# A change to a kernel

A Trainium2 kernel in raw Bass. Each change is traced through the code before it is run; then its result is given, and at the end why.

## The inputs

From the reference program:

~~~python
D_MODEL = 1024
BATCH = 1
SEQ = 2048
DEPTH = 1
DEC_BATCH = 8
DEC_SEQ = 8
PAST_LEN = 4096
PAGE_SIZE = 128
SSM_WIDTH = D_MODEL // 2
SSM_GROUP = 16
N_SSM_GROUPS = SSM_WIDTH // SSM_GROUP
SSM_STATE = 64
ATTN_WIDTH = D_MODEL - SSM_WIDTH
HEAD_DIM = 64
N_HEADS = ATTN_WIDTH // HEAD_DIM
N_KV_HEADS = 2
GQA = N_HEADS // N_KV_HEADS
KV_WIDTH = N_KV_HEADS * HEAD_DIM
IN_WIDTH = SSM_WIDTH + ATTN_WIDTH + 2 * KV_WIDTH
WINDOW = 128
BLOCK = 128
NUM_BUCKETS = 32
MAX_DISTANCE = 128
N_EXPERT_GROUPS = 4
EXPERTS_PER_GROUP = 4
N_EXPERTS = N_EXPERT_GROUPS * EXPERTS_PER_GROUP
TOP_K = 2
D_EXPERT = 256
N_MOD = 6
EPS = 1e-6
NEG_INF = -1e30
kernel_name = "hymba_s5_swa_sink_hmoe_decode_step"
~~~

The reference program's inputs, by name, type and shape:

~~~text
x_prompt: float32 [1, 2048, 1024]
x_sample: float32 [8, 8, 1024]
cache_k: float32 [1, 8, 128, 2, 64]
cache_v: float32 [1, 8, 128, 2, 64]
state_ssm_re: float32 [1, 8, 32, 64]
state_ssm_im: float32 [1, 8, 32, 64]
c_prompt: float32 [1, 1024]
c_sample: float32 [8, 1024]
rel_bias_table: float32 [32, 8]
w_ada: float32 [1, 1024, 6144]
b_ada: float32 [1, 6144]
g_pre_mix: float32 [1, 1024]
g_post_mix: float32 [1, 1024]
g_pre_ffn: float32 [1, 1024]
g_post_ffn: float32 [1, 1024]
w_in: float32 [1, 1024, 1280]
ssm_lam_re: float32 [1, 32, 64]
ssm_lam_im: float32 [1, 32, 64]
ssm_log_dt: float32 [1, 32]
ssm_b_re: float32 [1, 32, 64, 16]
ssm_b_im: float32 [1, 32, 64, 16]
ssm_c_re: float32 [1, 32, 16, 64]
ssm_c_im: float32 [1, 32, 16, 64]
ssm_d: float32 [1, 512]
w_glu: float32 [1, 512, 512]
b_glu: float32 [1, 512]
attn_sinks: float32 [1, 8]
g_ssm_out: float32 [1, 512]
g_attn_out: float32 [1, 512]
w_out: float32 [1, 1024, 1024]
w_group_router: float32 [1, 1024, 4]
b_group_router: float32 [1, 4]
w_expert_router: float32 [1, 1024, 4, 4]
b_expert_router: float32 [1, 4, 4]
w_exp_gate: float32 [1, 16, 1024, 256]
w_exp_up: float32 [1, 16, 1024, 256]
w_exp_down: float32 [1, 16, 256, 1024]
~~~

## The kernel

This version passes the check below. Parts that the changes do not touch are left out, as marked.

~~~python
import math
from contextlib import ExitStack
import numpy as np
import concourse.bass as bass
from concourse import mybir
F32 = mybir.dt.float32
F32R = mybir.dt.float32r
BF16 = mybir.dt.bfloat16
I32 = mybir.dt.int32
U32 = mybir.dt.uint32
ALU = mybir.AluOpType
ACT = mybir.ActivationFunctionType
AX = mybir.AxisListType
P = 128
D = 1024
KD = D // P
# ... lines 17 to 30 left out
WIN = 128
NBUCKET = 32
NH, NKV, GQ = 8, 2, 4
NE, EPG, NEG_ = 16, 4, 4
# ... lines 35 to 37 left out
class Semaphores:
# ... lines 39 to 42 left out
    def get(self, name):
        self.held.append(self.nc.alloc_semaphore(name=name))
# ... lines 45 to 58 left out
    def sb(self, name, shape, dt=F32):
        return self.stack.enter_context(self.nc.sbuf_tensor(f"{self.tag}_{name}", shape, dt))
# ... lines 61 to 66 left out
class Routing:
    def place(self, nc, area, at):
        self.area, self.at = area, at
# ... lines 70 to 75 left out
    def constants(self, s):
        self.first_gu = [s.sem(f"first_gu{e}") for e in range(NSL)]
        self.x2_stored, self.hn_stored = s.sem("x2_stored"), s.sem("hn_stored")
        self.rc, self.before = (s.stack.enter_context(s.nc.sbuf_tensor(f"route_{n}", [P, w], F32, side="right")) for n, w in (("rc", RCW), ("before", P)))
# ... lines 80 to 85 left out
class Steps:
    def __init__(self, eng, sem):
        self.eng, self.sem, self.base, self.n = eng, sem, 0, 0
    def then(self, ins):
        ins.then_inc(self.sem, 1)
        self.n += 1
        self.eng.wait_ge(self.sem, self.base + self.n)
    def mark(self, ins):
        ins.then_inc(self.sem, 1)
        self.n += 1
# ... lines 96 to 124 left out
def front(nc, T, top, cT):
    with Stage(nc, top, "fr") as s:
# ... lines 127 to 149 left out
        ident, junk = s.sb("ident", [P, P]), s.sb("junk", [P, D], BF16)
# ... lines 151 to 164 left out
        ps_t, ps_m, ps_x = s.ps("ps_t", [P, 2, 512]), s.ps("ps_m", [P, 3, 512]), s.ps("ps_x", [P, 3, 512])
# ... lines 166 to 176 left out
        squared, meaned, rooted, rstd_ready = (s.sem(n) for n in ("squared", "meaned", "rooted", "rstd"))
        hn_ready, t_done, moved_a, moved_v = s.sem("hn_ready"), s.sem("t_done"), s.sem("moved_a"), s.sem("moved_v")
        mm_done, out_a, out_v = s.sem("mm_done"), s.sem("out_a"), s.sem("out_v")
        reduced, sins, step, pstep, e_ready, singles = (s.sem(n) for n in ("reduced", "sins", "step", "pstep", "e_ready", "singles"))
# ... lines 181 to 276 left out
        def _(pool):
# ... lines 278 to 284 left out
            for h in range(2):
                at = 64 + 32 * h
# ... lines 287 to 536 left out
        def _(dve):
# ... lines 538 to 540 left out
            def ts(out, a, s1, s2, o1, o2):
                then(vec.tensor_scalar(out, a, s1, s2, o1, o2))
            def tt(out, a, b, op):
                then(vec.tensor_tensor(out, a, b, op))
# ... lines 545 to 568 left out
            def move(t):
                for h in range(2):
                    part = slice(4 * h, 4 * h + 4)
# ... lines 572 to 823 left out
        self.tab, self.neg, self.hot = s.sb("tab", [NBUCKET + 1, NH]), s.sb("neg", [NBUCKET + 1, COPIES, NH]), s.sb("hot", [NBUCKET + 1, BW])
# ... lines 825 to 849 left out
        sb = held.sb
        self.ident, self.sink, self.bias = sb("ident", [P, P]), sb("sink", [P, NH]), sb("bias", [P, NH, 2 * WIN])
# ... lines 852 to 872 left out
        sb = s.sb
# ... lines 874 to 892 left out
        for r, part in enumerate(("re", "im")):
# ... lines 894 to 901 left out
def s5(nc, T, top, cT, first, proj_stored):
    with Stage(nc, top, "s5") as s:
        ident, swap = first.ident, s.sb("swap", [P, P])
# ... lines 905 to 921 left out
        states, y_done, yT_ready, y_flipped, y_out = (s.sem(n) for n in ("states", "y_done", "yT_ready", "y_flipped", "y_out"))
        turned, added, g_ready, a_ready, b_ready, h_ready = (s.sem(n) for n in ("turned", "added", "g_ready", "a_ready", "b_ready", "h_ready"))
# ... lines 924 to 996 left out
        def _(act):
            C = nc.scalar.activation
# ... lines 999 to 1191 left out
RG = 32
PIECES = 4
class MixingWeights:
    def __init__(self, held, plan):
        sb = held.sb
# ... lines 1197 to 1199 left out
        at = -(-held.nc.sbuf_base // 32) * 32
# ... lines 1201 to 1209 left out
        sb = held.sb
        self.y, self.at, self.z2 = sb("y", [P, 2, SW]), sb("at", [P, 2, AW]), sb("z2", [P, 2, SW])
# ... lines 1212 to 1258 left out
        sb = s.sb
# ... lines 1260 to 1263 left out
def attention(nc, T, top, mw, first, early, staging):
# ... lines 1265 to 1267 left out
    with Stage(nc, top, "at") as s:
        ident, bias, sink, qk = first.ident, first.bias, first.sink, first.qk
# ... lines 1270 to 1283 left out
        ps_s, ps_q, ps_t, ps_o = s.ps("ps_s", [P, 4, 512]), s.ps("ps_q", [P, 512]), s.ps("ps_t", [P, 2, 512]), s.ps("ps_o", [P, 512])
# ... lines 1285 to 1422 left out
        def _(dve):
# ... lines 1424 to 1431 left out
            def minima(p, half):
# ... lines 1433 to 1443 left out
                else:
                    k0 = WIN * blocks_of(ORDER[p])[0]
                    dve.wait_ge(sunk, 1)
                    for h in HEADS[half]:
                        at = h % 2 * 2 * WIN
# ... lines 1449 to 1518 left out
        def _(pe):
# ... lines 1520 to 1550 left out
            def scores(p, half):
# ... lines 1552 to 1562 left out
                else:
                    t = ORDER[p]
                    k0 = WIN * blocks_of(t)[0]
                    for g in range(2):
                        for kv in range(NKV):
                            rows, h = slice(kv * HD, (kv + 1) * HD), kv * GQ + 2 * half + g
                            at = g * 2 * WIN
# ... lines 1570 to 1572 left out
            def turn(p, half):
# ... lines 1574 to 1583 left out
                else:
                    for n, h in enumerate(HEADS[half]):
                        for k in blocks_of(ORDER[p]):
                            at = (n % 2 * 2 + k) * P
# ... lines 1588 to 1645 left out
def mixing(nc, T, top, m, lg, plan, ident):
    with Stage(nc, top, "mx") as s:
        w_rt, b_glu, g_s, g_a, mod = m.w_rt, m.b_glu, m.g_s, m.g_a, m.mod
        y, at, x = m.y, m.at, s.sb("x", [P, 2, D])
# ... lines 1650 to 1659 left out
        ps_t, ps_g, ps_m, ps_z = s.ps("ps_t", [P, 2, 512]), s.ps("ps_g", [P, 512]), s.ps("ps_m", [P, 2, D]), s.ps("ps_z", [P, 512])
# ... lines 1661 to 1663 left out
        S = {n: s.sem(n) for n in names}
        blk = s.block()
        HALF = NPT // 2
        LAST = NT - 1
# ... lines 1668 to 1673 left out
        def run(eng, step, pairs=HALF - 1):
# ... lines 1675 to 1749 left out
        def _(pool):
            nc.gpsimd.memset(half[:, :], -0.5).then_inc(S["halved"], 1)
            pool.wait_ge(S["halved"], 1)
            def power(u, src, col, n, scales, part, ready):
                pool.wait_ge(S[src], u.t + 1)
                pool.sem_inc(S["passed"], 1)
                a = st[:, u.par, :]
                for m, c in enumerate(scales):
                    last = nc.gpsimd.tensor_scalar(a[:, col + m:col + m + 1], a[:, col + m:col + m + 1], c, EPS, ALU.mult, ALU.add)
                    last.then_inc(S[part], 1)
                pool.wait_ge(S[part], u.t * len(scales) + len(scales))
# ... lines 1761 to 1775 left out
        def _(act):
# ... lines 1777 to 1783 left out
            def square_attn(u):
                A(j4[:, :], at[:, u.par, :], ACT.Square, accum_out=st[:, u.par, 5:6]).then_inc(S["ss5"], 1)
# ... lines 1786 to 1832 left out
            for n in ("sq_ready", "th1_ready"):
                act.sem_inc(S[n], 2)
# ... lines 1835 to 1842 left out
            end = Tile(0, LAST)
            act.dma_start(x2v[:, LAST:LAST + 1, :], x[:, end.par, :].unsqueeze(1)).then_inc(plan.x2_stored, 16)
            act.wait_ge(S["hn_ready"], NT)
            act.dma_start(hnv[:, LAST:LAST + 1, :], hn[:, end.par, :].unsqueeze(1)).then_inc(plan.hn_stored, 16)
# ... lines 1847 to 1850 left out
        def _(dve):
# ... lines 1852 to 1860 left out
            def move_z(u, hi=zT[:, :, :], lo=z_lo[:, :, :]):
                dve.wait_ge(S["z_hi"], u.t + 1)
                vec.tensor_tensor(lo, ps_z[:, :].rearrange("p (k n) -> p k n", k=4), hi.bitcast(F32), ALU.subtract).then_inc(S["z_moved"], 1)
            def move_h(u):
                for h in range(2):
                    part = slice(4 * h, 4 * h + 4)
                    dve.wait_ge(S["h_moved_a"], u.t * 2 + h + 1)
                    vec.tensor_tensor(h_lo[:, part, :], ps_t[:, h, :].rearrange("p (k n) -> p k n", k=4), hT[:, part, :].bitcast(F32),
                                      ALU.subtract).then_inc(S["h_moved_v"], 1)
# ... lines 1870 to 1876 left out
            def norms(u):
                dve.wait_ge(S["r34"], u.t + 1)
                vec.scalar_tensor_tensor(hc[:, u.par, 0:SW], o4[:, :], st[:, u.par, 6:7], g_s[:, :], ALU.mult, ALU.mult)
                vec.scalar_tensor_tensor(hc[:, u.par, SW:], at[:, u.par, :], st[:, u.par, 7:8], g_a[:, :], ALU.mult, ALU.mult).then_inc(S["hc_ready"], 1)
# ... lines 1881 to 1928 left out
            for n, k in (("z_ready", 1), ("glu_used", 1), ("mix_used", 2), ("lg_used", 1), ("g_step", 2), ("w_ready", 2)):
                dve.sem_inc(S[n], k)
# ... lines 1931 to 1952 left out
        def _(pe):
# ... lines 1954 to 1992 left out
            def route(u):
# ... lines 1994 to 1996 left out
                for k in range(KD):
                    at = k % 4 * RG
# ... lines 1999 to 2026 left out
            end = Tile(0, LAST)
# ... lines 2028 to 2037 left out
NWHOLE, NPAIR = 38, 5
# ... lines 2039 to 2041 left out
NSL = 3
# ... lines 2043 to 2054 left out
MAGIC_R = 12582912.0
RC = {}
# ... lines 2057 to 2072 left out
def moe(nc, T, top, lg, plan_in):
    E16 = [P, NT, NE]
    with Stage(nc, top, "ex") as s:
        rc, before = plan_in.rc, plan_in.before
# ... lines 2077 to 2079 left out
        wd_hi, ident = s.sb("wd_hi", [P, 2, D], F32R), s.sb("ident", [P, P])
        own = lambda name, at, shape, dt=F32: nc.alloc_sbuf_tensor_at(f"ex_{name}", shape, dt, offset=at)
        at = -(-nc.sbuf_base // 32) * 32
        x_lo_odd = s.sb("x_lo_odd", [P, KD, P], F32R)
        before_h, ones_h, A = own("before_h", at, [P, P], BF16), own("ones_h", at + 256, [P, P], BF16), own("A", at + 512, E16, BF16)
        f17 = {n: own(n, at + 1088 + k * 96, [P, NT]) for k, n in enumerate(("mg", "gp", "m1", "m2", "e2", "den", "top1"))}
        f68 = {n: own(n, at + 1760 + k * 288, [P, NT, 4]) for k, n in enumerate(("ohg", "eq", "ex", "sel", "tmp", "oh1", "oh2"))}
        plan_in.fence(s)
        s.sb("gap", [P, 16])
        nt, end, begin = s.sb("nt", [P, NE]), s.sb("end", [P, NE]), s.sb("begin", [P, NE])
        sd, st_, sp_ = (s.sb(n, [P, 2 * NT]) for n in ("sd", "stau", "srow"))
        tail = s.sb("tail", [P, NT, 4])
# ... lines 2092 to 2098 stand in the diff
        wgu, wd = plan_in.wgu, plan_in.wd
        x, at_xT = s.sb("x", [P, U, D + 4]), -(-nc.sbuf_base // 32) * 32
        xT = [s.sb(f"xT{n}", [P, KD, P], F32R) for n in range(2)]
        xT_whole = [own(f"xT_whole{n}", at_xT + n * KD * P * 4, [P, KD, P]) for n in range(2)]
        at_x_lo = -(-nc.sbuf_base // 32) * 32
# ... lines 2104 to 2108 left out
        wd_lo, a_hi, a_lo = (s.sb(n, [P, 2, k], F32R) for n, k in (("wd_lo", D), ("a_hi", P), ("a_lo", P)))
        wd_spare = [own("wd_spare0", at_wd_hi, [P, 2, D]), own("wd_spare1", at_row5, [P, 2, D])]
        aT = own("aT", at_row5 + 2 * D * 4, [P, 2, P])
        at_lo = -(-nc.sbuf_base // 32) * 32
        w_lo = s.sb("w_lo", [P, 2, KD * 2 * DE], F32R)
# ... lines 2114 to 2120 stand in the diff
        cmp_h = o_all[0:1, 0:2 * NHALF * NE].rearrange("p (a h e) -> p a h e", a=2, e=NE)
        hits = [o_all[:, a:a + (NT * NTILE + 1) // 2].bitcast(BF16)[:, 0:NT * NTILE].rearrange("p (t n) -> p t n", n=NTILE) for a in (6 * TE, 2 * TE)]
        sumt, slot = o_all[:, 4 * TE:5 * TE].rearrange("p (e t) -> p e t", t=NT), o_all[:, 5 * TE:6 * TE].rearrange("p (t e) -> p t e", e=NE)
        ps_t, ps_h, ps_a, ps_o = s.ps("ps_t", [P, 2, 512]), s.ps("ps_h", [P, 2, 512]), s.ps("ps_a", [P, 512]), s.ps("ps_o", [P, D])
        G2 = wd[:, 4 * D:6 * D].rearrange("p (n d) -> p n d", d=D)
        spare_hi, spare_lo = (nc.alloc_sbuf_tensor_at(f"ex_spare{n}", [P, 8, D], F32, offset=at) for n, at in enumerate((at_hi, at_lo)))
        x2_first, row5 = own("x2_first", at_x_lo, [P, D]), own("row5", at_row5, [P, 768])
        x2_of = lambda t: x2_first[:, :] if t < 1 else spare_hi[:, t - 1, :] if t < 5 else spare_lo[:, t - 5, :] if t < 9 else wgu[:, (t - 9) * D:(t - 8) * D]
        w5 = lambda k: wd[:, k * D:(k + 1) * D] if k < 6 else w5_rest[:, k - 6, :]
        bias5, gain5, c5 = row5[:, 0:256], row5[:, 256:512], row5[:, 512:768].rearrange("p (k n) -> p k n", k=KD)
        norm, eps = s.sb("norm", [P, NT, 3]), s.sb("eps", [P, 1])
# ... lines 2132 to 2138 stand in the diff
        C = {n: rc[:, a:a + w] for n, (a, w) in RC.items()}
        half = lambda n: slice(0, NT) if n == 0 else slice(NT, 2 * NT)
        blk = s.block()
        for n in range(U):
# ... lines 2143 to 2149 left out
        for e in range(NSL):
# ... lines 2151 to 2156 left out
        LAST = NT - 1
# ... lines 2158 to 2172 left out
        def _(sp):
            w_row5 = T["w_ada"][0, :, 5 * D:6 * D].rearrange("(k p) n -> p k n", p=P)
            sp.sem_inc(S["gu", 0], 32)
            sp.sem_inc(S["d", 0], 16)
            sp.dma_start(ident[:, :], T["ident"]).then_inc(S["ident_in"], 16)
            sp.dma_start(wd[:, :].rearrange("p (k n) -> p k n", n=D), w_row5[:, 0:6, :]).then_inc(S["w5_in"], 16)
            sp.dma_start(c5, T["cT"].rearrange("p (k n) -> p k n", k=KD)).then_inc(S["w5_in"], 16)
            plan_in.load_first(sp, T, range(NSL - 1, NSL))
            sp.wait_ge(plan_in.hn_stored, 16)
            sp.dma_start(w5_rest[:, :, :], w_row5[:, 6:8, :]).then_inc(S["w5_in"], 16)
            sp.wait_ge(S["mm5"], 1)
            for e in range(NSL):
                sp.dma_start(d_slots[:, e, :, :], dv[:, e, :, :]).then_inc(S["first_d", e], 16)
            def store_row5():
                sp.wait_ge(S["row5"], 1)
                for a in range(4):
                    sp.dma_start(T["mods"][:, 5, a * 256:(a + 1) * 256], bias5[32 * a:32 * a + NRW, :]).then_inc(S["out5"], 16)
            sp.wait_ge(S["planned"], 1)
            def expert(t):
                e = sp.value_load(plan[0:1, 0, bass.ds(t, 1)], min_val=0, max_val=NE - 1)
                fresh = sp.value_load(plan[0:1, 1, bass.ds(t, 1)], min_val=0, max_val=1)
                return e, fresh, sp.value_load(plan[0:1, 2, bass.ds(t, 1)], min_val=0, max_val=NSL - 1)
            def gate_up_weights(t, n):
                e, fresh, slot = expert(t)
                sp.wait_ge(S["w_split"], t * PARTS + PARTS)
                for half, view in enumerate((gv, uv)):
                    sp.dma_start(gu_slots[:, bass.ds(slot, 1), half, :], view[:, bass.ds(e, 1), :], cond=fresh).then_inc(S["gu", n], 16)
            def down_weights(t, n):
                e, fresh, slot = expert(t)
                sp.wait_ge(S["d_done"], t + 1)
                sp.dma_start(d_slots[:, bass.ds(slot, 1), :, :], dv[:, bass.ds(e, 1), :, :], cond=fresh).then_inc(S["d", n], 16)
# ... lines 2204 to 2224 left out
            def half_gate_up(step, side):
                ring = GU_RING[side]
                e, there = half_expert(step, side, side == 0 and 1 <= step < ring)
                if step >= ring:
                    sp.wait_ge(S["gu_done"], NWHOLE + step - ring + 1)
                elif side or step == 0:
                    sp.wait_ge(S["w_split"], (NWHOLE + NSL) * PARTS)
                else:
                    sp.wait_ge(S["gu_done"], NWHOLE - 1 if step < 3 else NWHOLE)
                for half, view in enumerate((gv, uv)):
                    sp.dma_start(gu_of(step, side)[:, half, :].unsqueeze(1), view[:, bass.ds(e, 1), :], **there).then_inc(S["half_gu", side, step % ring], 16)
            def half_down(step, side):
                ring = D_RING[side]
                e, there = half_expert(step, side, side == 0 and 1 <= step < ring)
                if step >= ring:
                    sp.wait_ge(S["d_done"], NSL + NWHOLE + step - ring + 1)
                elif side or step == 0:
                    sp.wait_ge(S["d_split"], 2 * NWHOLE)
                else:
                    sp.wait_ge(S["d_done"], NSL + NWHOLE)
                sp.dma_start(d_of(step, side).unsqueeze(1), dv[:, bass.ds(e, 1), :, :], **there).then_inc(S["half_d", side, step % ring], 16)
            def load_x2_past(step, tiles):
                sp.wait_ge(S["gu_done"], NWHOLE + step + 1)
# ... lines 2248 to 2253 left out
            sp.wait_ge(S["halved"], 1)
# ... lines 2255 to 2285 left out
            sp.wait_ge(S["d_done"], NSL + NTILE)
            sp.wait_ge(S["out5"], 4 * 16)
            sp.dma_start(G2[:, 0, :], mod_row(T, 5)).then_inc(S["G2_in"], 16)
            sp.wait_ge(S["st_even"], (EVEN + 1) * 16)
            sp.wait_ge(S["st_odd"], (ODD + 1) * 16)
            for t in range(NT):
                load_f(t)
                if t == 8:
                    for b in range(DB):
                        sp.dma_start(G2[b * DT:(b + 1) * DT, 1, :], mod_row(T, 5, 1 + b, DT)).then_inc(S["G2_samples"], 16)
            sp.wait_ge(S["y_out"], NT * 16)
        @blk.gpsimd
        def _(pool):
            pool.dma_start(free[0:16, 0:2], T["rconst"][0:16, 0:2]).then_inc(S["st_even"], 16)
            pool.dma_start(free[0:16, 2:4], T["rconst"][0:16, 2:4]).then_inc(S["st_odd"], 16)
            nc.gpsimd.memset(row5[:, 0:512], 0.0).then_inc(S["cleared5"], 1)
            pool.wait_ge(S["cleared5"], 1)
            for a in range(4):
# ... lines 2304 to 2309 stand in the diff
            chain = Steps(pool, S["weighed"])
            def weigh(t):
                n = t % U
                pool.wait_ge(S["x", n], (t // U + 1) * 16)
                chain.then(nc.gpsimd.tensor_scalar(eq2[:, :], x[:, n, D + 2:], C["place"][:, t:t + 1], None, ALU.is_equal))
                chain.then(nc.gpsimd.tensor_tensor(wt2[:, :], eq2[:, :], x[:, n, D:D + 2], ALU.mult))
                nc.gpsimd.tensor_tensor(wt[:, n:n + 1], wt2[:, 0:1], wt2[:, 1:2], ALU.add).then_inc(S["wt_ready"], 1)
            def gather(t):
                pool.indirect_dma_start(x[:, t % U, :], None, T["hn2"], bass.IndirectOffsetOnAxis(rows[:, t:t + 1], 0)).then_inc(S["x", t % U], 16)
            def store(t):
# ... lines 2320 to 2322 left out
                pool.indirect_dma_start(T["acc"], bass.IndirectOffsetOnAxis(to[:, t:t + 1], 0), o[:, t % 2, :], None, compute_op=ALU.add).then_inc(sem("st", t % 2), 16)
            def refill(t):
                pool.wait_ge(S["x_flipped"], t + 1)
# ... lines 2326 to 2331 left out
            pool.wait_ge(S["to_ready"], 1)
# ... lines 2333 to 2340 left out
            for n, t in enumerate(BY_POOL):
                pool.wait_ge(S["x2", t], 16)
                pool.wait_ge(S["gained"], n + 1)
                nc.gpsimd.tensor_tensor(f_of(t), f_of(t), x2_of(t), ALU.add).then_inc(S["y_pool"], 1)
        @blk.scalar
        def _(act):
            act.sem_inc(S["o_out_a"], 2)
            A = nc.scalar.activation
            act.wait_ge(S["de"], 1)
            A(f68["ex"][:, :, :], f68["ex"][:, :, :], ACT.Exp).then_inc(S["exped"], 1)
            act.wait_ge(S["de"], 2)
            A(f17["e2"][:, :], f17["e2"][:, :], ACT.Exp).then_inc(S["exped"], 1)
            def move_x(t, par):
                act.wait_ge(S["x_flipped"], t + 1)
                for h in range(2):
                    A(xT[par][:, 4 * h:4 * h + 4, :], ps_t[:, h, :].rearrange("p (k n) -> p k n", k=4), ACT.Copy).then_inc(S["x_moved_a"], 1)
            def round_w(t, par, parts, slot):
                for c in parts:
                    A(w_hi[:, par, c * PW:(c + 1) * PW], wgu[:, bass.ds(slot * (KD * 2 * DE) + c * PW, PW)], ACT.Copy).then_inc(S["w_rounded"], 1)
# ... lines 2360 to 2362 left out
            def gate(t, par):
                act.wait_ge(S["gu_done"], t + 1)
                A(th[:, :], ps_h[:, par, 0:DE], ACT.Tanh, scale=0.5).then_inc(S["th_ready"], 1)
# ... lines 2366 to 2368 left out
            def round_d(t, n, q, slot):
                act.wait_ge(S["d", n], q * 16 + 16)
                for k in range(2):
                    A(wd_hi[:, k, :], wd[:, bass.ds(slot * (2 * D) + k * D, D)], ACT.Copy).then_inc(S["d_rounded"], 1)
            def slot_of(t):
                return act.value_load(plan[0:1, 2, bass.ds(t, 1)], min_val=0, max_val=NSL - 1)
            def out(t, par, q):
                act.wait_ge(S["d_done"], t + NSL + 1)
# ... lines 2377 to 2381 left out
            act.wait_ge(S["tailed"], 1)
            act.dma_start(T["hn2"].rearrange("(n p) d -> p n d", p=P)[:, :, D:], tail[:, :, :]).then_inc(S["tail_out"], 16)
            act.wait_ge(plan_in.x2_stored, 16)
            for n in range(2):
                act.wait_ge(S["hit"], n + 1)
                if n == 0:
                    for t in range(NT):
                        last = A(Tq[:, t, 1, :], hits[0][:, t, :], ACT.Copy, scale=float(t))
                    last.then_inc(S["tiled"], 1)
                A(Tq[:, half(n), 0, :], hits[n], ACT.Copy, scale=C["q"]).then_inc(S["numbered"], 1)
            move_x(0, 0)
            act.wait_ge(S["planned"], 1)
# ... lines 2394 to 2423 left out
            def move_x_whole(t):
                act.wait_ge(S["x_flipped"], t + 1)
                for h in range(2):
                    A(xT_whole[t % 2][:, 4 * h:4 * h + 4, :], ps_t[:, h, :].rearrange("p (k n) -> p k n", k=4), ACT.Copy).then_inc(S["x_moved_a"], 1)
# ... lines 2428 to 2439 left out
            act.wait_ge(S["eps_set"], 1)
            A(norm[:, 0, 1:2], eps[:, :], ACT.Sqrt).then_inc(S["warm"], 1)
            act.wait_ge(S["warm"], 1)
            act.wait_ge(S["x_moved_a"], 2 * NTILE)
            act.wait_ge(S["G2_in"], 16)
            A(ps_gain, G2[:, 0, :], ACT.Copy).then_inc(S["gain_moved"], 1)
            def root(t):
                R = rows_of(t)
                act.wait_ge(S["f", t], 16)
                A(junk[R, :], f_of(t)[R, :], ACT.Square, accum_out=norm[R, t, 0:1]).then_inc(S["summed"], 1)
                act.wait_ge(S["summed"], t + 1)
                A(norm[R, t, 1:2], norm[R, t, 0:1], ACT.Sqrt, scale=1.0 / D, bias=eps[R, :]).then_inc(S["rooted"], 1)
            def store_y(t):
                if t in BY_POOL:
                    act.wait_ge(S["y_pool"], BY_POOL.index(t) + 1)
                else:
                    act.wait_ge(S["y_ready"], BY_DVE.index(t) + 1)
                dst = T["o_y_sample"].rearrange("b t d -> (b t) d") if t == LAST else yv[:, t, :]
                act.dma_start(dst, f_of(t)[rows_of(t), :]).then_inc(S["y_out"], 16)
# ... lines 2459 to 2465 left out
        def _(dve):
            vec = nc.vector
            dve.sem_inc(S["w_split"], NSL * PARTS)
            chain = Steps(dve, S["step"])
            tt = lambda o, a, b, op: chain.then(vec.tensor_tensor(o, a, b, op))
            ts = lambda o, a, x, y, p, q: chain.then(vec.tensor_scalar(o, a, x, y, p, q))
            red = lambda o, a, op: chain.then(vec.tensor_reduce(o, a, AX.X, op))
# ... lines 2473 to 2482 left out
            vec.memset(eps[:, :], EPS).then_inc(S["eps_set"], 1)
# ... lines 2484 to 2487 left out
            vec.tensor_tensor(ex[:, :, :], gl, over4(mg), ALU.subtract).then_inc(S["de"], 1)
            dve.wait_ge(S["de"], 1)
# ... lines 2490 to 2495 left out
            vec.tensor_tensor(e2, m2, m1, ALU.subtract).then_inc(S["de"], 1)
            dve.wait_ge(S["de"], 2)
# ... lines 2498 to 2502 left out
            vec.tensor_tensor(A[:, :, :], OH[:, 0, :, :], OH[:, 1, :, :], ALU.add).then_inc(S["hot"], 1)
            dve.wait_ge(S["exped"], 2)
# ... lines 2505 to 2510 left out
            dve.wait_ge(S["counted"], 1)
            counts = prod[:, 1, :, :].rearrange("p t e -> p (t e)").rearrange("p (e t) -> p e t", e=NE)
            chain.then(vec.tensor_copy(counts, ps_c.rearrange("p (t e) -> p e t", t=NT)))
            chain.then(vec.tensor_tensor_scan(sumt[:, :, :].rearrange("p e t -> p (e t)"), C["keep"], counts.rearrange("p e t -> p (e t)"), 0.0, ALU.mult, ALU.add))
            ts(nt[:, :], sumt[:, :, NT - 1], 1.0 / P, (HROWS - 1.0) / P - 0.5 + 0.5 / P, ALU.mult, ALU.add)
            ts(nt[:, :], nt[:, :], MAGIC_R, None, ALU.add, ALU.bypass)
            chain.then(vec.scalar_tensor_tensor(nt[:, :], nt[:, :], -MAGIC_R, C["least"], ALU.add, ALU.max))
            chain.mark(vec.scalar_tensor_tensor(odd[:, :], nt[:, :], -float(P), sumt[:, :, NT - 1], ALU.mult, ALU.add))
            chain.then(vec.tensor_tensor_scan(end[:, :], ones16[:, :], nt[:, :], 0.0, ALU.mult, ALU.add))
            ts(odd[:, :], odd[:, :], 0.5, None, ALU.is_ge, ALU.bypass)
            chain.then(vec.tensor_tensor_scan(odd_end[:, :], ones16[:, :], odd[:, :], 0.0, ALU.mult, ALU.add))
            ts(begin[:, 0:1], end[:, NE - 1:NE], odd_end[:, NE - 1:NE], -float(NWHOLE), ALU.add, ALU.add)
            ts(begin[:, :], odd_end[:, :], begin[:, 0:1], None, ALU.is_gt, ALU.bypass)
            tt(begin[:, :], begin[:, :], odd[:, :], ALU.mult)
# ... lines 2525 to 2530 stand in the diff
            chain.then(vec.tensor_scalar(top_row[:, :], end[:, NE - 1:NE].broadcast_to([P, NE]), float(P), float(SPLIT_AT), ALU.mult, ALU.max))
            chain.then(vec.tensor_tensor_scan(odd_end[:, :], ones16[:, :], odd[:, :], 0.0, ALU.mult, ALU.add))
            chain.mark(vec.tensor_tensor(top_row[:, :], top_row[:, :], end_row[:, :], ALU.subtract))
            tt(odd_at[:, :], odd_end[:, :], odd[:, :], ALU.subtract)
            chain.mark(vec.scalar_tensor_tensor(odd_at[:, :], odd_at[:, :], float(HROWS), top_row[:, :], ALU.mult, ALU.add))
            tt(sumt[:, :, :], sumt[:, :, :], counts, ALU.subtract)
            tt(sumt[:, :, :], sumt[:, :, :], begin[:, :].unsqueeze(2).broadcast_to([P, NE, NT]), ALU.add)
            tt(slot[:, :, :], sumt[:, :, :].rearrange("p e t -> p t e"), ps_r.rearrange("p (t e) -> p t e", t=NT), ALU.add)
            beyond, by_tile = prod[:, 0, :, :], lambda a: a[:, :].unsqueeze(1).broadcast_to([P, NT, NE])
            tt(beyond, slot[:, :, :], by_tile(end_row), ALU.is_ge)
# ... lines 2541 to 2551 left out
            dve.sem_inc(S["tailed"], 1)
# ... lines 2553 to 2555 left out
            ts(st_[:, :], st_[:, :], -MAGIC_R, None, ALU.add, ALU.bypass)
            chain.then(vec.scalar_tensor_tensor(sp_[:, :], st_[:, :], -float(P), sd[:, :], ALU.mult, ALU.add))
            wide_t, wide_p = [P, NT, NTILE], [P, NT, P]
            for n in range(2):
                vec.tensor_tensor(hits[n], st_[:, half(n)].unsqueeze(2).broadcast_to(wide_t), C["tau"].unsqueeze(1).broadcast_to(wide_t), ALU.is_equal).then_inc(S["hit"], 1)
            dve.wait_ge(plan_in.x2_stored, 16)
            dve.wait_ge(S["hit"], 2)
            vec.tensor_tensor(Tq[:, half(1), 1, :], hits[1], C["tile"][:, half(1)].unsqueeze(2).broadcast_to(wide_t), ALU.mult).then_inc(S["tiled_late"], 1)
            for n in range(2):
                vec.tensor_tensor(Pm[:, half(n), :], sp_[:, half(n)].unsqueeze(2).broadcast_to(wide_p), C["iota"].unsqueeze(1).broadcast_to(wide_p), ALU.is_equal).then_inc(S["matched"], 1)
            def split_w(t, par, parts, slot):
                for c in parts:
# ... lines 2568 to 2601 stand in the diff
                    dve.wait_ge(S["x_moved_a"], t * 2 + h + 1)
                    vec.tensor_tensor(x_lo[par][:, part, :], ps_t[:, h, :].rearrange("p (k n) -> p k n", k=4), xT[par][:, part, :].bitcast(F32),
                                      ALU.subtract).then_inc(S["x_moved_v"], 1)
            def split_d(t, slot):
                dve.wait_ge(S["a_moved"], t + 1)
                vec.scalar_tensor_tensor(a_lo[:, :, :], ps_a[:, 0:2 * P].rearrange("p (k n) -> p k n", k=2), 0.5, a_hi[:, :, :].bitcast(F32), ALU.mult, ALU.subtract).then_inc(S["a_split"], 1)
                for k in range(2):
                    dve.wait_ge(S["d_rounded"], t * 2 + k + 1)
                    vec.tensor_tensor(wd_lo[:, k, :], wd[:, bass.ds(slot * (2 * D) + k * D, D)], wd_hi[:, k, :].bitcast(F32), ALU.subtract).then_inc(S["d_split"], 1)
            def slot_of(t):
                return dve.value_load(plan[0:1, 2, bass.ds(t, 1)], min_val=0, max_val=NSL - 1)
            split_w(0, 0, range(1, PARTS), 0)
            def plan_halves():
                wide_h = [1, NHALF, NE]
                expert_h, there, rest = (eh[:, n, :] for n in range(3))
                past = top_row[0:1, 0:1]
# ... lines 2618 to 2627 left out
                ts(expert_h, expert_h, NE - 1.0, None, ALU.min, ALU.bypass)
                ts(there, rest, -1.0, 2.0 * NE, ALU.mult, ALU.add)
                ts(there, there, 1.0, None, ALU.min, ALU.bypass)
                vec.tensor_copy(plan_h[:, :, :], eh[:, 0:2, :]).then_inc(S["halved"], 1)
                dve.wait_ge(S["halved"], 1)
            def gate(t, n):
                par = n % 2
                dve.wait_ge(S["th_ready"], t + 1)
                vec.scalar_tensor_tensor(sg[:, :], th[:, :], 1.0, ps_h[:, par, 0:DE], ALU.add, ALU.mult).then_inc(S["sg_ready"], 1)
                dve.wait_ge(S["sg_ready"], t + 1)
# ... lines 2638 to 2643 stand in the diff
            split_w(1, 1, range(PARTS // 2, PARTS), slot_of(1))
            dve.wait_ge(S["consts5"], 8 * 16)
            vec.tensor_tensor(bias5, ps_h[:, 1, 0:256], bias5, ALU.add).then_inc(S["mod5"], 1)
            dve.wait_ge(S["mod5"], 1)
            vec.tensor_tensor(bias5, bias5, gain5, ALU.mult).then_inc(S["row5"], 1)
# ... lines 2649 to 2652 left out
            dve.wait_ge(S["out5"], 4 * 16)
# ... lines 2654 to 2672 left out
            def finish(t):
                R = rows_of(t)
                dve.wait_ge(S["rooted"], t + 1)
                vec.reciprocal(norm[R, t, 2:3], norm[R, t, 1:2]).then_inc(S["rstd"], 1)
                dve.wait_ge(S["rstd"], t + 1)
                gain = G2[R, 1, :] if t == LAST else ps_gain
                if t in BY_POOL:
                    vec.scalar_tensor_tensor(f_of(t), f_of(t), norm[R, t, 2:3], gain, ALU.mult, ALU.mult).then_inc(S["gained"], 1)
                    return
                vec.scalar_tensor_tensor(ps_f[R, :], f_of(t)[R, :], norm[R, t, 2:3], gain, ALU.mult, ALU.mult).then_inc(S["g_ready"], 1)
                dve.wait_ge(S["g_ready"], BY_DVE.index(t) + 1)
                if t >= NKEPT:
                    dve.wait_ge(S["x2", t], 16)
                vec.tensor_tensor(f_of(t)[R, :], ps_f[R, :], x2_of(t)[R, :], ALU.add).then_inc(S["y_ready"], 1)
            dve.wait_ge(S["gain_moved"], 1)
            for t in range(NT):
                if t == LAST:
                    dve.wait_ge(S["G2_samples"], DB * 16)
                finish(t)
        @blk.tensor
        def _(pe):
            pe.sem_inc(S["d_done"], NSL)
            pe.wait_ge(S["hot"], 1)
# ... lines 2696 to 2701 stand in the diff
                pe.wait_ge(S["numbered"], n + 1)
                for i in range(half(n).start, half(n).stop):
                    last = nc.tensor.matmul(ps_i, Pm[:, i, :], Tq[:, i, :, :].rearrange("p a n -> p (a n)"), start=(i == 0), stop=(i == 2 * NT - 1))
            last.then_inc(S["turned"], 1)
            pe.wait_ge(S["w5_in"], 3 * 16)
# ... lines 2707 to 2709 left out
            last.then_inc(S["mm5"], 1)
            x_columns = lambda n, k: x[:, n, 0:D].rearrange("p (c k) -> p k c", k=KD)[:, k, :]
            def flip_x(t, n, q, first=False):
                pe.wait_ge(S["x", n], q * 16 + 16)
                if not first:
                    pe.wait_ge(S["x_moved_v"], t * 2)
# ... lines 2716 to 2728 stand in the diff
                    last = nc.tensor.transpose(ps_a[:, k * P:(k + 1) * P], a[:, k * P:(k + 1) * P], ident[:, :])
                last.then_inc(S["a_flipped"], 1)
            def down(t):
                pe.wait_ge(S["a_moved"], t + 1)
                pe.wait_ge(S["a_split"], t + 1)
                pe.wait_ge(S["d_split"], t * 2 + 2)
                for c in range(2):
                    at = slice(c * 512, (c + 1) * 512)
                    pe.wait_ge(S["o_out_a"], t * 2 + c + 1)
                    for k in range(2):
                        last = three_products(nc, ps_o[:, at], a_hi[:, k, :], a_lo[:, k, :], wd_hi[:, k, at], wd_lo[:, k, at], k == 0, k == 1)
                last.then_inc(S["d_done"], 1)
            def steps(t0, i, n):
                for k in range(1, n + 1):
                    gate_up(t0 + k, k % U)
# ... lines 2744 to 2753 stand in the diff
            with pe.Fori(0, NWHOLE // U - 1) as i:
                steps(i * U, i, U)
            def flip_x_whole(t):
                pe.wait_ge(S["x", t % U], (t // U + 1) * 16)
                pe.wait_ge(*((S["x_moved_v"], t * 2) if t == NWHOLE else (S["x_moved_a"], t * 2)))
                for k in range(KD):
                    last = nc.tensor.transpose(ps_t[:, k // 4, k % 4 * P:(k % 4 + 1) * P], x_columns(t % U, k), ident[:, :])
                last.then_inc(S["x_flipped"], 1)
            def gate_up_halves(t):
                pe.wait_ge(S["x_moved_a"], t * 2 + 2)
                step = t - NWHOLE
# ... lines 2765 to 2770 left out
                last.then_inc(S["gu_done"], 1)
            def down_halves(t):
# ... lines 2773 to 2776 left out
                for c in range(2):
                    at = slice(c * 512, (c + 1) * 512)
# ... lines 2779 to 2811 left out
def hybrid_layer(nc, T):
# ... lines 2813 to 2815 left out
    with Semaphores(nc) as top, Stage(nc, None, "kept") as kept, Stage(nc, top, "route") as route:
        lg = kept.sb("lg", [P, NT, NR])
        with Semaphores(nc) as late, Stage(nc, late, "held") as held:
# ... lines 2819 to 2823 left out
            with Stage(nc, late, "mw") as weights:
                plan = Routing()
# ... lines 2826 to 2857 left out
~~~

## The check

Each version is built for the chip and then run in the instruction-level simulator with its race detector on. The run must end, and the outputs must be finite and agree with the reference within bounds. A version can fail by a data race, a semaphore race, a deadlock, NaN or inf, wrong values, a read of memory that it has not written, or a refusal by the build. The simulator fills memory that was never written with NaN and refuses most reads of bytes that still belong to an earlier tile.

## Change 1, to the kernel above

~~~diff
--- before.py
+++ after.py
@@ -2092,7 +2092,8 @@
         wts, sf = (tail[:, :, 2 * n:2 * n + 2].rearrange("p t k -> p k t") for n in range(2))
         rowf, none, rows, to = s.sb("rowf", [P, NTILE]), s.sb("none", [P, NTILE]), s.sb("rows", [P, NTILE], U32), s.sb("to", [P, NTILE], U32)
         eq2, wt2, wt = s.sb("eq2", [P, 2]), s.sb("wt2", [P, 2]), s.sb("wt", [P, U])
-        et, plan = s.sb("et", [1, 4, NWHOLE]), s.sb("plan", [1, 3, NWHOLE], I32)
+        plan = s.sb("plan", [1, 3, NWHOLE], I32)
+        listed, both = s.sb("listed", [P, 3, NE]), s.sb("both", [P, 2, NE])
         eh, plan_h = s.sb("eh", [1, 3, NHALF]), s.sb("plan_h", [1, 2, NHALF], I32)
         used, odd, odd_end, odd_at, end_row, top_row = (s.sb(n, [P, NE]) for n in ("used", "odd", "odd_end", "odd_at", "end_row", "top_row"))
         ones16 = s.sb("ones16", [P, NE])
@@ -2114,7 +2115,6 @@
         w5_rest = nc.alloc_sbuf_tensor_at("ex_w5_rest", [P, 2, D], F32, offset=at_lo + KD * 2 * DE * 4)
         gates = s.sb("gates", [P, 3 * DE])
         th, sg, a = (gates[:, n * DE:(n + 1) * DE] for n in range(3))
-        cmp = gates[0:1, 0:NWHOLE * NE].rearrange("p (t e) -> p t e", e=NE)
         o, free = plan_in.o, s.sb("free", [16, 4])
         o_all, TE = o[:, :, :].rearrange("p n d -> p (n d)"), NT * NE
         OH, prod = (o_all[:, n * 2 * TE:(n + 1) * 2 * TE].rearrange("p (k t e) -> p k t e", k=2, e=NE) for n in range(2))
@@ -2132,7 +2132,7 @@
         f_of = lambda t: spare_hi[:, t + 4, :] if t < 4 else spare_lo[:, t, :] if t < 8 else wgu[:, t * D:(t + 1) * D] if t < 12 else x[:, t - 12, 0:D] if t < 16 else wd[:, 2 * D:3 * D]
         ps_gain, ps_f = (a[:, :, :].rearrange("p n d -> p (n d)") for a in (ps_t, ps_h))
         junk = wd[:, 3 * D:4 * D]
-        names = ("halved G2_in G2_samples eps_set warm tailed hit tiled tiled_late numbered tail_out weighed wt_ready to_ready summed rooted rstd gained gain_moved y_pool g_ready y_ready y_out cleared5 consts5 w5_in mm5 mod5 row5 out5 ident_in step de exped hot counted planned matched turned rows_ready x_flipped x_moved_a x_moved_v w_rounded w_split d_rounded d_split a_split gu_done th_ready "
+        names = ("halved ended listing listed spread_out G2_in G2_samples eps_set warm tailed hit tiled tiled_late numbered tail_out weighed wt_ready to_ready summed rooted rstd gained gain_moved y_pool g_ready y_ready y_out cleared5 consts5 w5_in mm5 mod5 row5 out5 ident_in step de exped hot counted planned matched turned rows_ready x_flipped x_moved_a x_moved_v w_rounded w_split d_rounded d_split a_split gu_done th_ready "
                  "sg_ready a_ready a_flipped a_moved d_done o_out_a st_even st_odd").split()
         S = {n: s.sem(n) for n in names}
         ps_r, ps_c, ps_i = ps_o[:, 0:NT * NE], ps_o[:, 512:512 + NT * NE], ps_a[:, 0:2 * NTILE]
@@ -2304,6 +2304,36 @@
                 q = slice(a * 256, (a + 1) * 256)
                 pool.dma_start(bias5[32 * a:32 * a + NRW, :], T["b_ada"][:, 5 * D + a * 256:5 * D + (a + 1) * 256].partition_broadcast(NRW)).then_inc(S["consts5"], 16)
                 pool.dma_start(gain5[32 * a:32 * a + NRW, :], T["g_post_ffn"][:, q].partition_broadcast(NRW)).then_inc(S["consts5"], 16)
+            def list_tiles():
+                steps = Steps(pool, S["listing"])
+                tt = lambda o, a, b, op: nc.gpsimd.tensor_tensor(o, a, b, op)
+                ts = lambda o, a, x, y, p, q: nc.gpsimd.tensor_scalar(o, a, x, y, p, q)
+                past, order, before_it = (listed[:, n, :] for n in range(3))
+                steps.mark(ts(both[:, 0, :], end[:, :], end[:, NE - 1:NE], None, ALU.is_lt, ALU.bypass))
+                steps.mark(ts(both[:, 1, :], nt[:, :], 0.5, None, ALU.is_ge, ALU.bypass))
+                steps.mark(ts(past, end[:, :], C["q"], None, ALU.is_lt, ALU.bypass))
+                steps.then(ts(before_it, end[:, :], 1.0, C["q"], ALU.add, ALU.is_lt))
+                steps.then(tt(both[:, 0, :], both[:, 0, :], both[:, 1, :], ALU.mult))
+                steps.mark(tt(order, past, both[:, 0, :], ALU.mult))
+                steps.then(tt(before_it, before_it, both[:, 0, :], ALU.mult))
+                for n in (8, 4, 2, 1):
+                    steps.then(tt(listed[:, :, 0:n], listed[:, :, 0:n], listed[:, :, n:2 * n], ALU.add))
+                expert, at, last_at, fresh, far, third = past[:, 0:1], order[:, 0:1], before_it[:, 0:1], order[:, 1:2], past[:, 2:3], before_it[:, 1:2]
+                steps.mark(ts(expert, expert, NE - 1.0, None, ALU.min, ALU.bypass))
+                steps.mark(ts(third, at, 1.0 / NSL, 0.5 / NSL - 0.5, ALU.mult, ALU.add))
+                steps.mark(ts(far, at, 1.0 - NSL, None, ALU.add, ALU.bypass))
+                steps.then(ts(fresh, at, last_at, None, ALU.is_gt, ALU.bypass))
+                steps.mark(ts(third, third, MAGIC_R, None, ALU.add, ALU.bypass))
+                steps.then(tt(past[:, 3:4], expert, at, ALU.subtract))
+                steps.mark(ts(third, third, -MAGIC_R, None, ALU.add, ALU.bypass))
+                steps.then(tt(far, far, past[:, 3:4], ALU.max))
+                steps.mark(ts(third, third, -float(NSL), None, ALU.mult, ALU.bypass))
+                steps.then(ts(far, far, 0.5, None, ALU.is_ge, ALU.bypass))
+                steps.mark(tt(fresh, fresh, far, ALU.mult))
+                steps.then(tt(third, third, at, ALU.add))
+            pool.wait_ge(S["ended"], 1)
+            list_tiles()
+            pool.sem_inc(S["listed"], 1)
             pool.wait_ge(plan_in.hn_stored, 16)
             pool.wait_ge(S["tail_out"], 16)
             pool.wait_ge(S["rows_ready"], 1)
@@ -2525,6 +2555,7 @@
             chain.mark(vec.tensor_tensor(odd[:, :], odd[:, :], begin[:, :], ALU.subtract))
             tt(nt[:, :], nt[:, :], begin[:, :], ALU.add)
             chain.then(vec.tensor_tensor_scan(end[:, :], ones16[:, :], nt[:, :], 0.0, ALU.mult, ALU.add))
+            dve.sem_inc(S["ended"], 1)
             tt(begin[:, :], end[:, :], nt[:, :], ALU.subtract)
             ts(begin[:, :], begin[:, :], float(P), None, ALU.mult, ALU.bypass)
             chain.mark(vec.tensor_scalar(end_row[:, :], end[:, :], float(P), None, ALU.mult))
@@ -2568,34 +2599,19 @@
                     dve.wait_ge(S["w_rounded"], t * PARTS + c + 1)
                     vec.tensor_tensor(w_lo[:, par, c * PW:(c + 1) * PW], wgu[:, bass.ds(slot * (KD * 2 * DE) + c * PW, PW)],
                                       w_hi[:, par, c * PW:(c + 1) * PW].bitcast(F32), ALU.subtract).then_inc(S["w_split"], 1)
+            dve.wait_ge(S["spread_out"], 1)
+            vec.tensor_copy(plan[:, :, :], ps_t[0:1, 0, 0:3 * NWHOLE].rearrange("p (a t) -> p a t", a=3)).then_inc(S["planned"], 1)
             split_w(0, 0, range(1), 0)
+            dve.wait_ge(S["planned"], 1)
             dve.wait_ge(S["turned"], 1)
             chain.then(vec.tensor_copy(rowf[:, :], ps_i[:, NTILE:]))
             chain.then(vec.scalar_tensor_tensor(rowf[:, :], rowf[:, :], float(P), ps_i[:, 0:NTILE], ALU.mult, ALU.add))
             vec.tensor_scalar(rows[:, :], rowf[:, :], -1.0, 0.0, ALU.add, ALU.max).then_inc(S["rows_ready"], 1)
             by_expert = lambda a: a[0:1, :].unsqueeze(1)
-            tt(cmp[:, :, :], C["tau"][0:1, 0:NWHOLE].unsqueeze(2).broadcast_to([1, NWHOLE, NE]), by_expert(end).broadcast_to([1, NWHOLE, NE]), ALU.is_ge)
-            ts(none[:, :], rowf[:, :], 0.0, None, ALU.is_equal, ALU.bypass)
-            chain.then(vec.scalar_tensor_tensor(none[:, :], none[:, :], C["nowhere"], rowf[:, :], ALU.mult, ALU.add))
-            vec.tensor_scalar(to[:, :], none[:, :], -1.0, None, ALU.add).then_inc(S["to_ready"], 1)
-            expert, fresh, slot_w, order = (et[:, n, :] for n in range(4))
-            red(expert, cmp[:, :, :], ALU.add)
-            ts(expert, expert, NE - 1.0, None, ALU.min, ALU.bypass)
-            tt(used[0:1, :], end[0:1, :], end[0:1, NE - 1:NE].broadcast_to([1, NE]), ALU.is_lt)
-            chain.then(vec.scalar_tensor_tensor(used[0:1, :], nt[0:1, :], 0.5, used[0:1, :], ALU.is_ge, ALU.mult))
-            tt(cmp[:, :, :], cmp[:, :, :], by_expert(used).broadcast_to([1, NWHOLE, NE]), ALU.mult)
-            red(order, cmp[:, :, :], ALU.add)
-            chain.mark(vec.memset(fresh[:, 0:1], 0.0))
-            tt(slot_w, expert, order, ALU.subtract)
-            tt(fresh[:, 1:], order[:, 1:], order[:, 0:NWHOLE - 1], ALU.not_equal)
-            chain.then(vec.scalar_tensor_tensor(slot_w, order, 1.0 - NSL, slot_w, ALU.add, ALU.max))
-            chain.then(vec.scalar_tensor_tensor(fresh, slot_w, 0.5, fresh, ALU.is_gt, ALU.mult))
-            ts(slot_w, order, 1.0 / NSL, 0.5 / NSL - 0.5, ALU.mult, ALU.add)
-            ts(slot_w, slot_w, MAGIC_R, None, ALU.add, ALU.bypass)
-            ts(slot_w, slot_w, -MAGIC_R, None, ALU.add, ALU.bypass)
-            chain.then(vec.scalar_tensor_tensor(slot_w, slot_w, -float(NSL), order, ALU.mult, ALU.add))
-            vec.tensor_copy(plan[:, :, :], et[:, 0:3, :]).then_inc(S["planned"], 1)
-            dve.wait_ge(S["planned"], 1)
+            def targets():
+                ts(none[:, :], rowf[:, :], 0.0, None, ALU.is_equal, ALU.bypass)
+                chain.then(vec.scalar_tensor_tensor(none[:, :], none[:, :], C["nowhere"], rowf[:, :], ALU.mult, ALU.add))
+                vec.tensor_scalar(to[:, :], none[:, :], -1.0, None, ALU.add).then_inc(S["to_ready"], 1)
             def move_x(t, par):
                 for h in range(2):
                     part = slice(4 * h, 4 * h + 4)
@@ -2638,6 +2654,7 @@
                 dve.wait_ge(S["wt_ready"], t + 1)
                 vec.scalar_tensor_tensor(a[:, :], sg[:, :], wt[:, n:n + 1], ps_h[:, par, DE:], ALU.mult, ALU.mult).then_inc(S["a_ready"], 1)
             move_x(0, 0)
+            targets()
             dve.wait_ge(S["mm5"], 1)
             split_w(1, 1, range(PARTS // 2), slot_of(1))
             move_x(1, 1)
@@ -2696,6 +2713,11 @@
             a16 = A[:, :, :].rearrange("p t e -> p (t e)")
             nc.tensor.matmul(ps_r, before_h[:, :], a16, start=True, stop=True)
             nc.tensor.matmul(ps_c, ones_h[:, :], a16, start=True, stop=True).then_inc(S["counted"], 1)
+            pe.wait_ge(S["ident_in"], 16)
+            pe.wait_ge(S["listed"], 1)
+            for n, column in enumerate((listed[:, 0, 0:1], listed[:, 1, 1:2], listed[:, 2, 1:2])):
+                last = nc.tensor.matmul(ps_t[0:1, 0, n * NWHOLE:(n + 1) * NWHOLE], column, ident[:, 0:NWHOLE], start=True, stop=True)
+            last.then_inc(S["spread_out"], 1)
             for n in range(2):
                 pe.wait_ge(S["matched"], n + 1)
                 pe.wait_ge(S["tiled_late" if n else "tiled"], 1)
@@ -2716,13 +2738,14 @@
                 for k in range(KD):
                     last = nc.tensor.transpose(ps_t[:, k // 4, k % 4 * P:(k % 4 + 1) * P], x_columns(n, k), ident[:, :])
                 last.then_inc(S["x_flipped"], 1)
-            def gate_up(t, n):
+            def gate_up(t, n, part=range(KD)):
                 pe.wait_ge(S["x_moved_v"], t * 2 + 2)
                 pe.wait_ge(S["w_split"], (t + NSL + 1) * PARTS)
                 halves = [w[:, n % 2, :].rearrange("p (h m) -> p h m", h=2) for w in (w_hi, w_lo)]
-                for k in range(KD):
+                for k in part:
                     last = three_products(nc, ps_h[:, n % 2, :], xT[n % 2][:, k, :], x_lo[n % 2][:, k, :], by_k(halves[0], k), by_k(halves[1], k), k == 0, k == KD - 1)
-                last.then_inc(S["gu_done"], 1)
+                if part.stop == KD:
+                    last.then_inc(S["gu_done"], 1)
             def flip_a(t):
                 pe.wait_ge(S["a_ready"], t + 1)
                 for k in range(2):
@@ -2744,10 +2767,11 @@
                     flip_x(t0 + k + 2, (k + 2) % U, i + (k + 2) // U)
                     down(t0 + k - 1)
                     flip_a(t0 + k)
-            pe.wait_ge(S["ident_in"], 16)
+            pe.wait_ge(S["planned"], 1)
             flip_x(0, 0, 0, True)
+            gate_up(0, 0, range(KD // 2))
             flip_x(1, 1, 0)
-            gate_up(0, 0)
+            gate_up(0, 0, range(KD // 2, KD))
             flip_x(2, 2, 0)
             flip_a(0)
             pe.wait_ge(S["mod5"], 1)
~~~

### Trace

1. The hunks, in order.
   - Tiles: `et` goes; `listed` [P,3,NE] and `both` [P,2,NE] arrive; `plan` stays.
   - `cmp`, a view of `gates`, goes.
   - Four semaphores arrive: `ended`, `listing`, `listed`, `spread_out`.
   - Pool gets `list_tiles()`, placed before its `hn_stored` wait.
   - DVE gets `sem_inc(S["ended"], 1)` after the scan into `end`.
   - DVE's plan arithmetic goes. `plan` is now copied from `ps_t[0:1, 0, 0:114]`, and the `to` rows move into `targets()`, run after `move_x(0, 0)`.
   - PE gets three matmuls into `ps_t` bank 0.
   - `gate_up` takes a `part`. Tile 0 is split around `flip_x(1, 1, 0)`, and the first flip waits on `planned`.

2. Space and placement. `et` took 4·38·4 = 608 bytes; the new tiles take 192 + 128 = 320, so the total shrinks. A different question is whether Pool now writes bytes that a store from the stage before still reads, since `et` was written only after `dve.wait_ge(plan_in.x2_stored, 16)` and `listed` is not. The in-flight rows are 4 KiB each (`x[:, end.par, :]`, `hn[:, end.par, :]`). `nt`/`end` below and `odd` above are both written before that wait in the passing code. Between them lie `sd`, `stau`, `srow`, `tail`, four rows of NTILE = 43 (688 bytes), small tiles, `plan` and `eh`/`plan_h`, well under 4 KiB. A 4 KiB row cannot cover `listed` without also covering `end` or `odd`. That closes for `listed` and `both`. Later tiles slide down by a few hundred bytes; the placement lines of `Routing` are left out and nothing printed shows a clash.

3. Inputs of `list_tiles`. `nt` and `end` are written by `tt(nt...)` and a `chain.then` scan, each waited for before `ended`. They hold values on all 128 partitions, since the counts come from the `ones_h` matmul. Does DVE overwrite them while Pool reads? The removed code read `end` and `nt` as true values after the same DVE lines, and the printed lines after `ended` only read them. No overwrite is shown.

4. Step counts on Pool. Marks 1, 2, 3 (`both0`, `both1`, `past`), then 4 (`before_it`). Then 5 multiplies `both0` by `both1`, both finished at 4. Mark 6 and then 7 use `both0` after wait 5. The tree for n = 8, 4, 2, 1 waits at 8, 9, 10, 11; each writes 0:n and reads n:2n after the previous one ended. Marks 12 (`expert` min), 13 (`third`), 14 (`far`), then 15 (`fresh`). Mark 16 adds MAGIC to `third`, then 17 writes `expert - at` after 12 is done. Mark 18, then 19 (`far` max); mark 20, then 21; mark 22 (`fresh` times `far`, both done), then 23 (`third + at`, with 20 done at 21). Is a partial count ever enough to pass a wait? Each wait equals every increment issued so far, so no. All operands stay in their own partition, so the Trainium skill's GPSIMD warning about one Pool instruction reading partitions that a different core wrote does not bite.

5. Scratch columns. `fresh` is `order[:, 1:2]`, `third` is `before_it[:, 1:2]`, `far` is `past[:, 2:3]`, with `past[:, 3:4]` as a temporary. All are reused only after wait 11, and none of these scratch columns is column 0 of its row.

6. Values. Is `end < C["q"]` the old `tau >= end`? `rows` is `rowf - 1` and `none` tests `rowf == 0`, with `rowf` built from `C["q"]`, so q is partition + 1. Then `end < p + 1` is `end <= p`. `end + 1 < q` is `end <= p - 1`, the preceding tile.
   - Tile 0: an expert with `end` 0 has `nt` 0, so `order` is 0, `last_at` 0 and `fresh` 0, as the old memset gave.
   - Middle tile: `order` never falls along tiles, so `is_gt` equals `not_equal`.
   - `far` = max(at-2, expert-at) >= 0.5 equals the old `> 0.5` on integers.
   - Slot: (order-1)/3 rounded gives 0, 0, 0, 1 for orders 0, 1, 2, 3; times -3 plus order gives 0, 1, 2, 0. It matches.
   - Tile 37 is partition 37, inside 128.

7. The spread. `column` is a [128,1] stationary and `ident[:, 0:NWHOLE]` moves, so output j is column[j]. Every partition is finite, so no 0·NaN arises. The order is expert, fresh, slot, which is what `plan` rows 0, 1, 2 feed to `value_load`. Three `start=True` matmuls share bank 0 of `ps_t`. The Trainium skill's PSUM page says that `first_mm` clears bits and not data, and none of the three accumulates, so 114 columns survive. TensorE writes PSUM from SBUF operands and VectorE reads one PSUM operand, both legal. `ident_in` is waited for, and the ident DMA comes first on SP.

8. Who next touches `ps_t`? PE's `ps_i` work is in `ps_a` and the row-5 product is read from `ps_h[:, 1]`. `flip_x(0, 0, 0, True)` comes after `pe.wait_ge(S["planned"], 1)`, raised by the copy that reads `ps_t`. Neither an overwrite nor a bank collision can happen.

9. Cycles. Pool needs `ended`, which comes from DVE after `exped` and `counted`. PE raises `counted` before waiting on `listed`. DVE waits on `spread_out` after giving `hit` and `matched`. ACT waits on `planned` only after `move_x(0, 0)`, which needs `x_flipped`. PE's flip needs `planned` (DVE) and gather 0 (Pool, after `rows_ready`). DVE reaches `rows_ready` after the `w_rounded` of part 0, as before. No loop among these.

10. `targets()` now waits behind `move_x(0, 0)`, hence behind gather 0. Does Pool gather only after `pool.wait_ge(S["to_ready"], 1)`? The calls to `gather` are in the left-out lines on either side of that wait. `rows_ready` is a separate, earlier wait, and `gather` reads `rows` while only `store` reads `to`. The printed structure puts gathers ahead, but the exact line is left out. `rowf` is its own tile and no printed line rewrites it in between.

11. Split `gate_up`. `range(4)` has stop 4 and gives no increment; `range(4, 8)` has stop 8 and gives the single `gu_done`; the default stops at 8. Start is at k = 0 only. Between the halves `flip_x(1, 1, 0)` writes `ps_t`, a different bank from `ps_h[:, 0]`, so the open group keeps its bits. It waits `x_moved_v` >= 2, already met. The first half needs `w_split` at 4·PARTS, and `split_w(0, 0, range(1, PARTS), 0)` stands before `move_x(0, 0)`, so DVE gives that count without waiting for that half. `ps_h` bank 1 is still guarded by `mod5`.

12. Leftovers. `et` and `cmp` have no printed readers. `used` stays allocated but its printed writer is gone; any reader would be in the left-out body of `plan_halves`, and none is printed. DVE's `slot_of` runs after its `planned` wait.

13. Weighing. No printed line yields a fault. The riskiest new access is the plan passing through `ps_t` bank 0, closed by `pe.wait_ge(S["planned"], 1)`. What is left is the unseen place of the first gathers against `to_ready` (a hang), the unseen `plan_halves` with `used`, and the shifted tiles. The forecast is a pass.

Verdict before the run: it passes the check (chance of passing: 82 in 100).

### Result

The version was refused by the build.

~~~text
AssertionError: tensor_tensor on nc.gpsimd: max with in0 dt.float32, in1 dt.float32 and out dt.float32 has no Pool-engine datapath: with a floating-point out the Pool engine runs only pow, or add, subtract and mult on floating-point inputs (neuron-cc: NCC_IBIR766 "the Pool engine only supports pow/add/subtract/mult for float TensorTensor", or NCC_IXCG966 / NCC_IXCG083 when in0 is a 32- or 64-bit integer); use nc.vector.tensor_tensor
  line 2297, in moe: @blk.gpsimd
  line 2335, in _: list_tiles()
  line 2329, in list_tiles: steps.then(tt(far, far, past[:, 3:4], ALU.max))
  line 2309, in <lambda>: tt = lambda o, a, b, op: nc.gpsimd.tensor_tensor(o, a, b, op)
~~~

## Trying a fix

The message rejects a `tensor_tensor` on `nc.gpsimd` whose operation is `max` and whose operands and output are float32. With a float output, Pool runs only pow, add, subtract and mult there. Lines 2297, 2335 and 2329 lead through `list_tiles()` to the added line `steps.then(tt(far, far, past[:, 3:4], ALU.max))`; line 2309 is the lambda that issues it. The other `tt` calls in `list_tiles` use only add, subtract and mult. The repair must supply the maximum in a form Pool accepts, still counted once. `past[:, 3:4]` holds one value per partition and `far` is one column, so `tensor_scalar` can take it as a pointer scalar. The build passed earlier `ts` calls with `ALU.min` and with the pointer scalar `last_at`. Moving this step to DVE would need further waits between Pool and DVE.

~~~diff
--- before.py
+++ after.py
@@ -2327,5 +2327,5 @@
                 steps.then(tt(past[:, 3:4], expert, at, ALU.subtract))
                 steps.mark(ts(third, third, -MAGIC_R, None, ALU.add, ALU.bypass))
-                steps.then(tt(far, far, past[:, 3:4], ALU.max))
+                steps.then(ts(far, far, past[:, 3:4], None, ALU.max, ALU.bypass))
                 steps.mark(ts(third, third, -float(NSL), None, ALU.mult, ALU.bypass))
                 steps.then(ts(far, far, 0.5, None, ALU.is_ge, ALU.bypass))
~~~

The patched step computes the same maximum, after the wait for 17 that covers both `far` and `past[:, 3:4]`, and keeps the count at 19. No tile or semaphore is added. The new risk is that Pool's `tensor_scalar` refuses `max`, though `min` and comparisons got through. The build stopped early, so a fault in the spread, a left-out reader of `used`, or the place of the first gathers may still show. A pass is likely. Chance of passing: 80 in 100.

The patched version passed the check.

The run confirms that Pool's `tensor_scalar` takes `ALU.max` with a pointer scalar and that the outputs agree with the reference; the patched version was not run on a chip. The patch cures the fault for the check. It keeps the maximum on Pool, and the count of 23, and gives up no overlap and no part of the change. No other printed Pool `tensor_tensor` needs mending.

## Why change 1 failed

The deciding rule comes from the build's message: which operations Pool accepts depends on the instruction form as well as on the dtype. Before the change, this maximum stood on VectorE, inside `vec.scalar_tensor_tensor(slot_w, order, 1.0 - NSL, slot_w, ALU.add, ALU.max)`. The rule for Pool therefore never applied to it.

On a chip. The build refuses this version, so no program exists and nothing reaches a chip.

The trace in hindsight. Steps 4 and 6 both passed over the refused line. Step 4 counted it, "then 19 (`far` max)", and step 6 checked its value. Neither asked whether Pool can run that operation in that instruction form.

Step 7 made a legality check, but only for the TensorE matmuls and the VectorE copy out of PSUM. The Pool instructions, which are the bulk of the new code, got none. Step 13's sentence "No printed line yields a fault" is therefore false, since the refused line is printed in the diff.

The printed code gave a cue. Pool's printed `tensor_tensor` calls before the change use only `ALU.mult` and `ALU.add`, while its `ALU.is_equal` is a `tensor_scalar`. The change moved the maximum to another engine and also to another form.

The step counts up to 23, the slot values and the 608 against 320 bytes hold. The doubts kept in step 13 were not the reported fault, and the patched version, with the same code in those places, passed.

To carry over. When arithmetic moves from VectorE to Pool, list each new Pool instruction by form, operation and dtype. A floating-point `tensor_tensor` there may use only pow, add, subtract or mult, whereas in the patched version `max` with a per-partition operand stands in `tensor_scalar`.
